# A change to a kernel

A Trainium2 kernel in Tile. Each change is traced through the code before it is run; then its result is given, and at the end why.

## The inputs

From the reference program:

~~~python
D_MODEL = 1024
BATCH = 1
SEQ = 1024
DEPTH = 2
CHUNK = 64
Q_BLOCK = 128
HEAD_DIM = 64
NEG_INF = -1e30
LN_EPS = 1e-5
RMS_EPS = 1e-6
MLA_HEADS = 8
MLA_Q_RANK = 384
MLA_KV_RANK = 256
MLA_NOPE = 64
MLA_ROPE = 32
MLA_V = 64
ROPE_THETA = 10000.0
SWA_HEADS = 8
SWA_KV_HEADS = 2
SWA_WINDOW = 128
SWA_LEFT_CHUNKS = SWA_WINDOW // CHUNK
FOX_HEADS = 8
CK_HEADS = 8
CK_LEFT_CHUNKS = 8
REL_MAX = 256
REL_TABLE = REL_MAX + CHUNK
D_FF = -(-8 * D_MODEL // (3 * 256)) * 256
DEEPNORM_ALPHA = (2 * DEPTH) ** 0.25
DEEPNORM_BETA = (8 * DEPTH) ** -0.25
AB_SPLITS = (MLA_Q_RANK, MLA_KV_RANK, MLA_ROPE, SWA_HEADS * HEAD_DIM, SWA_KV_HEADS * HEAD_DIM, SWA_KV_HEADS * HEAD_DIM)
CD_SPLITS = (FOX_HEADS * HEAD_DIM,) * 3 + (FOX_HEADS,) + (CK_HEADS * HEAD_DIM,) * 3
AB_MIX = MLA_HEADS * MLA_V + SWA_HEADS * HEAD_DIM
CD_MIX = (FOX_HEADS + CK_HEADS) * HEAD_DIM
kernel_name = 'hybrid_chunk_causal_mla_swa_fox_relpos_deepnorm'
_drawn_inputs = setup_inputs
def setup_inputs(seed: int = 0) -> dict:
    key = jax.random.key(seed)
    ks = jax.random.split(key, 20)
    ne, no = (DEPTH + 1) // 2, DEPTH // 2
    f32 = jnp.float32
    def normal(k, shape, scale):
        return jax.random.normal(k, shape, f32) * scale
    def gain(k, shape):
        return 1.0 + normal(k, shape, 0.02)
    return {
        'x': normal(ks[0], (BATCH, SEQ, D_MODEL), 1.0),
        'ab_w_in': normal(ks[1], (ne, D_MODEL, sum(AB_SPLITS)), D_MODEL ** -0.5),
        'ab_q_norm': gain(ks[2], (ne, MLA_Q_RANK)),
        'ab_w_uq': normal(ks[3], (ne, MLA_Q_RANK, MLA_HEADS * (MLA_NOPE + MLA_ROPE)), MLA_Q_RANK ** -0.5),
        'ab_kv_norm': gain(ks[4], (ne, MLA_KV_RANK)),
        'ab_w_ukv': normal(ks[5], (ne, MLA_KV_RANK, MLA_HEADS * (MLA_NOPE + MLA_V)), MLA_KV_RANK ** -0.5),
        'ab_sinks': normal(ks[6], (ne, SWA_HEADS), 0.5),
        'ab_w_out': normal(ks[7], (ne, AB_MIX, D_MODEL), DEEPNORM_BETA * AB_MIX ** -0.5),
        'cd_w_in': normal(ks[8], (no, D_MODEL, sum(CD_SPLITS)), D_MODEL ** -0.5),
        'cd_b_forget': jax.random.uniform(ks[9], (no, FOX_HEADS), dtype=f32, minval=1.0, maxval=5.0),
        'cd_rel_bias': normal(ks[10], (no, REL_TABLE, CK_HEADS), 0.2),
        'cd_w_out': normal(ks[11], (no, CD_MIX, D_MODEL), DEEPNORM_BETA * CD_MIX ** -0.5),
        'ln1_g': gain(ks[12], (DEPTH, D_MODEL)),
        'ln1_b': normal(ks[13], (DEPTH, D_MODEL), 0.02),
        'ffn_w_gate': normal(ks[14], (DEPTH, D_MODEL, D_FF), D_MODEL ** -0.5),
        'ffn_w_up': normal(ks[15], (DEPTH, D_MODEL, D_FF), D_MODEL ** -0.5),
        'ffn_w_down': normal(ks[16], (DEPTH, D_FF, D_MODEL), DEEPNORM_BETA * D_FF ** -0.5),
        'ln2_g': gain(ks[17], (DEPTH, D_MODEL)),
        'ln2_b': normal(ks[18], (DEPTH, D_MODEL), 0.02),
    }
def setup_inputs(seed=0):
    import zlib
    import numpy as np
    out = dict(_drawn_inputs(seed))
    spreads = {}
    factors = {'ab_q_norm': 8.0, 'ab_kv_norm': 8.0, 'ab_sinks': 74.785, 'cd_rel_bias': 8.0}
    for name, (base, spread) in spreads.items():
        noise = np.random.default_rng([zlib.crc32(name.encode()), seed]).standard_normal(out[name].shape)
        drawn = base * np.exp(spread * noise) if base else spread * noise
        out[name] = jnp.asarray(drawn.astype(out[name].dtype))
    for name, factor in factors.items():
        out[name] = (out[name] * factor).astype(out[name].dtype)
    return out
~~~

## The kernel

This version passes the check below. Parts that the changes do not touch are left out, as marked.

~~~python
import math
from contextlib import ExitStack
import numpy as np
import concourse.bass as bass
import concourse.tile as tile
from concourse import mybir
from concourse.masks import make_identity
from concourse._compat import with_exitstack
F32 = mybir.dt.float32
F32R = mybir.dt.float32r
AF = mybir.ActivationFunctionType
ALU = mybir.AluOpType
PSUM = bass.MemoryType.PSUM
DRAM = bass.MemoryType.DRAM
S = 1024
D = 1024
P = 128
KT = D // P
TT = S // P
HD = 64
FF = 2816
NF = FF // P
ALPHA = 4.0 ** 0.25
LN_EPS = 1e-5
RMS_EPS = 1e-6
NEG = -1e30
WC = 512
CFG = dict(gp=29, wrp=3, whp=5, sp=3, hp=3, bp=2, tp=2, pd=3, ps=2, pt=2, pv=1)
def fv(ap):
    return ap.bitcast(F32)
class Core:
    def __init__(self, ctx, tc):
        self.nc = nc = tc.nc
        self.tc = tc
        pool = lambda name, bufs, **kw: ctx.enter_context(tc.tile_pool(name=name, bufs=bufs, **kw))
        self.cp = pool("cp", 1)
        self.gp = pool("gp", CFG["gp"])
        self.wrp = pool("wrp", CFG["wrp"])
        self.whp = pool("whp", CFG["whp"])
        self.sp = pool("sp", CFG["sp"])
        self.hp = pool("hp", CFG["hp"])
        self.bp = pool("bp", CFG["bp"])
# ... lines 43 to 46 left out
        self.pd = pool("pd", CFG["pd"], space=PSUM)
        self.ps = pool("ps", CFG["ps"], space=PSUM)
        self.pt = pool("pt", CFG["pt"], space=PSUM)
# ... lines 50 to 52 left out
        self.ident = self.cp.tile([P, P], F32, name="ident")
        make_identity(nc, self.ident)
        self.mhalf = self.cp.tile([P, 1], F32, name="mhalf")
        nc.gpsimd.memset(self.mhalf, -0.5)
    def nm(self, s):
        self.n += 1
        return f"{s}_{self.n}"
    def g(self, dt=F32R):
        return self.gp.tile([P, 1024], dt, tag="g", name=self.nm("g"))
    def h(self):
        return self.hp.tile([P, 2, 1024], F32R, tag="h", name=self.nm("h"))
    def halves(self):
        h = self.h()
        return h[:, 0, :], h[:, 1, :]
    def s(self):
        return self.sp.tile([P, 1024], F32, tag="s", name=self.nm("s"))
    def t(self, tag="t"):
        return self.tp.tile([P, 512], F32, tag=tag, bufs=3 if tag == "dt" else 2, name=self.nm("t"))
    def b(self):
        return self.bp.tile([P, 1024], F32, tag="b", name=self.nm("b"))
    def m(self, w=1, tag="m"):
        return self.mp.tile([P, 8], F32, tag=tag, name=self.nm("m"))[:, 0:w]
    def psd(self):
        return self.pd.tile([P, 512], F32, tag="d", name=self.nm("pd"))
    def pss(self):
        return self.ps.tile([P, 512], F32, tag="s", name=self.nm("ps"))
    def pst(self):
        return self.pt.tile([P, 512], F32, tag="t", name=self.nm("pt"))
    def psv(self):
        return self.pv.tile([P, 512], F32, tag="v", name=self.nm("pv"))
    def split(self, hi, lo, src):
        self.nc.scalar.copy(hi, src)
        self.nc.vector.tensor_tensor(lo, src, fv(hi), op=ALU.subtract)
    def weight(self, src, cols, hl=None):
        raw = self.wrp.tile([P, WC], F32, tag="wr", name=self.nm("wr"))[:, 0:cols]
        if hl is None:
            hl = self.whp.tile([P, 2, WC], F32R, tag="wh", name=self.nm("wh"))
        hl = hl[:, :, 0:cols]
        self.nc.sync.dma_start(raw, src)
        if self.wpool:
            self.nc.scalar.copy(hl[:, 0, :], raw)
            self.nc.gpsimd.tensor_tensor(hl[:, 1, :], raw, fv(hl[:, 0, :]), op=ALU.subtract)
        else:
            self.split(hl[:, 0, :], hl[:, 1, :], raw)
        return hl
    def ftile(self, src, tile=lambda: None):
        return [self.weight(src[i], 512, tile()) for i in range(2)]
    def mm3(self, out, stat, mov, first, last):
        for i, (a, c) in enumerate(((0, 0), (0, 1), (1, 0))):
            self.nc.tensor.matmul(out, stat[a], mov[c], start=first and i == 0, stop=last and i == 2)
    def fproj(self, ws, xt, half):
        out = self.psd()
        for k in range(KT):
            hl = ws[k // 4]
            c = (k % 4) * P
            self.mm3(out, (hl[:, 0, c : c + P], hl[:, 1, c : c + P]), self.feat(xt, k, half), k == 0, k == KT - 1)
        return out
    def load_row_bcast(self, ap):
        t = self.b()
        self.nc.sync.dma_start(t, ap.partition_broadcast(P))
        return t
    def rstd(self, var, eps):
        r = self.m()
        self.nc.gpsimd.tensor_scalar(r, var, 1.0, eps, op0=ALU.mult, op1=ALU.add)
        r2 = self.m(1, "r2")
        self.nc.gpsimd.tensor_tensor(r2, r, self.mhalf, op=ALU.pow)
        return r2
    def ln_stats(self, y):
        nc = self.nc
        st = self.stp.tile([P, 2, 6], F32, tag="st", name=self.nm("st"))
        for i in range(2):
            nc.vector.bn_stats(st[:, i, :], y[:, i * 512 : i * 512 + 512])
        mv = self.m(2, "mv")
        nc.vector.bn_aggr(mv, st)
        return mv, self.rstd(mv[:, 1:2], LN_EPS)
    def ln_scale(self, y, stats, g):
        nc = self.nc
        mv, r = stats
        nm = self.m(1, "nm")
        nc.vector.scalar_tensor_tensor(nm, mv[:, 0:1], -1.0, r, op0=ALU.mult, op1=ALU.mult)
        nc.scalar.activation(y, y, AF.Identity, bias=nm, scale=r)
        nc.gpsimd.tensor_tensor(y, y, g, op=ALU.mult)
    def ln_turn(self, y, xt, tt):
        nc = self.nc
        for q in range(2):
            p = self.pst()
            for k in range(4):
                c = (q * 4 + k) * P
                nc.tensor.transpose(p[:, k * P : k * P + P], y[:, c : c + P], self.ident)
            o = slice(tt % 4 * P, tt % 4 * P + P)
            for k in range(2):
                hi, lo = (x[q * 2 + k][tt // 4][:, :, o] for x in xt)
                self.split(hi, lo, p[:, k * 256 : k * 256 + 256].rearrange("p (k c) -> p k c", k=2))
    def ln_pipe(self, y, g, b, xt, done):
        st = {}
        nc = self.nc
        n = TT if xt is not None else TT - 2
        def push(tt):
            if 0 <= tt - 1 < n:
                self.ln_scale(y[tt - 1], st[tt - 1], g)
            if tt < TT:
                st[tt] = self.ln_stats(y[tt])
            z = tt - 2
            if 0 <= z < TT:
                if z < n:
                    nc.vector.tensor_tensor(y[z], y[z], b, op=ALU.add)
                    done(z, y[z])
                if xt is not None:
                    self.ln_turn(y[z], xt, z)
            if n <= tt < TT:
                mv, r = st[tt]
                for op, s, row in ((ALU.subtract, mv[:, 0:1], g), (ALU.mult, r, b)):
                    for o in (slice(0, 512), slice(512, D)):
                        nc.vector.scalar_tensor_tensor(y[tt][:, o], y[tt][:, o], s, row[:, o], op0=op,
                                                       op1=ALU.mult if row is g else ALU.add)
                        if row is b:
                            done(tt, y[tt][:, o], o)
        return push
    def new_xt(self):
        return [[[self.g().rearrange("p (k c) -> p k c", k=2) for _ in range(2)] for _ in range(KT // 2)] for _ in range(2)]
    @staticmethod
    def feat(xt, k, half):
        return tuple(x[k // 2][half][:, k % 2, :] for x in xt)
    @staticmethod
    def feat_tt(xt, k, tt):
        o = slice(tt % 4 * P, tt % 4 * P + P)
        return tuple(x[k // 2][tt // 4][:, k % 2, o] for x in xt)
    def sums_x(self, xt):
        nc = self.nc
        r = []
        for l in range(2):
            b = lambda k, half: fv(xt[l][k][half])
            t = [(self.g() if 4 * l + i < 5 else self.s().bitcast(F32R)).rearrange("p (k c) -> p k c", k=2) for i in range(4)]
            for i, (x, z) in enumerate(((b(0, 1), b(0, 0)), (b(1, 1), fv(t[0])), (b(1, 1), b(0, 1)), (b(1, 0), fv(t[1])))):
                nc.gpsimd.tensor_tensor(t[i], x, z, op=ALU.subtract)
            r.append(t)
        return [(r[0][i], r[1][i]) for i in range(4)]
    def sums_w(self, wg, wu):
        nc = self.nc
        s = [x for _ in range(2) for x in self.b().bitcast(F32R).rearrange("p (s l c) -> s p l c", s=2, l=2)]
        k = lambda w, i: fv(w[0][:, :, i * 256 : i * 256 + 256])
        for i, (x, z, op) in enumerate(((k(wu, 0), k(wu, 1), ALU.add), (fv(s[0]), k(wg, 0), ALU.subtract),
                                        (k(wg, 0), k(wu, 0), ALU.subtract), (k(wg, 1), fv(s[1]), ALU.subtract))):
            nc.gpsimd.tensor_tensor(s[i], x, z, op=op)
        return s
    def cross(self, out, w, x, first, last):
        for i, (k, a) in enumerate(((0, 0), (0, 1), (1, 0), (1, 1))):
            self.nc.tensor.matmul(out, w[:, a, k * P : k * P + P], x[1 - a][:, k, :], start=first and i == 0, stop=last and i == 3)
    def gate_up(self, wg, wu, xt, xs):
        nc = self.nc
        ss = self.sums_w(wg, wu)
        blk = lambda w, i: w[0][:, :, i * 256 : i * 256 + 256]
        orig = lambda k, half: (xt[0][k][half], xt[1][k][half])
        def part(w, half, extra):
            p = self.psd()
            for k in range(KT):
                hl = w[k // 4]
                c = slice((k % 4) * P, (k % 4) * P + P)
                hi, lo = self.feat(xt, k, half)
                prods = ((0, hi),) if k < 4 else ((0, hi), (0, lo), (1, hi))
                for i, (a, x) in enumerate(prods):
                    nc.tensor.matmul(p, hl[:, a, c], x, start=k + i == 0, stop=extra is None and k == KT - 1 and i == 2)
            if extra is not None:
                self.cross(p, *extra, False, True)
            return p
        def single(p, w, x):
            self.cross(p, w, x, True, True)
            return p
        def add(x, z, tag):
            o = self.t(tag)
            nc.vector.tensor_tensor(o, x, z, op=ALU.add)
            return o
        def gated(g, u):
            nc.scalar.activation(g, g, AF.Silu)
            nc.vector.tensor_tensor(u, u, g, op=ALU.mult)
            return u
        m1 = self.t("dt")
        nc.scalar.copy(m1, single(self.psv(), blk(wg, 0), orig(0, 0)))
        g0 = add(part(wg, 0, (blk(wg, 1), orig(1, 0))), m1, "t")
        c21 = part(wu, 0, (blk(wu, 1), xs[3]))
        u2 = add(single(self.pst(), ss[1], xs[1]), m1, "dt")
        u3 = add(single(self.pst(), ss[2], xs[2]), u2, "dt")
        yield gated(g0, add(c21, u3, "o"))
        m5 = single(self.pst(), ss[0], xs[0])
        nc.vector.tensor_tensor(u2, m5, u2, op=ALU.add)
        nc.vector.tensor_tensor(u3, m5, u3, op=ALU.add)
        g1 = add(part(wg, 1, (ss[3], orig(1, 1))), u2, "t")
        yield gated(g1, add(part(wu, 1, None), u3, "o"))
    def swiglu_ln(self, xt, y, wgu, wd, lng, lnb, xt_next, done, open_ln):
        nc = self.nc
        xs = None
        cuts = list(range(0, NF - 4, 2)) + [NF - 4, NF]
        for c0, c1 in zip(cuts[:-1], cuts[1:]):
            hs, ds = [], []
            last = c1 == NF
            ws = {}
            plain = lambda f: f < 2 or f == NF - 1
            for f, half in [(f, half) for half in range(2) for f in (0, 1)] if c0 == 0 else [(f, half) for f in range(c0, c1) for half in range(2)]:
                if half == 0:
                    tile = (lambda: self.g().rearrange("p (l c) -> p l c", l=2)) if f == 1 else lambda: None
                    ws[f] = [self.ftile(wgu[2 * f + i], tile) for i in range(2)]
                    hs.append((self.g(), self.g()) if f == NF - 1 else self.halves())
                    if not plain(f):
                        gu = self.gate_up(*ws[f], xt, xs)
                h = hs[f - c0]
                o = slice(half * 512, half * 512 + 512)
                if plain(f):
                    pg = self.fproj(ws[f][0], xt, half)
                    sil = self.t()
                    nc.scalar.activation(sil, pg, AF.Silu)
                    pu = self.fproj(ws[f][1], xt, half)
                    hf = self.t("o")
                    nc.vector.tensor_tensor(hf, pu, sil, op=ALU.mult)
                else:
                    hf = next(gu)
                self.split(h[0][:, o], h[1][:, o], hf)
                if f == 0 and half == 0:
                    open_ln(TT)
                    open_ln(TT + 1)
            if c0 == 0:
                xs = self.sums_x(xt)
            if last:
                push = self.ln_pipe(y, self.load_row_bcast(lng), self.load_row_bcast(lnb), xt_next, done)
            for n in range(2):
                ds.append([self.weight(wd[f * P : f * P + P, n * 512 : n * 512 + 512], 512,
                                       self.g().rearrange("p (l c) -> p l c", l=2) if last and n == 1 and f >= NF - 3 else None)
                           for f in range(c0, c1)])
            for n, tt in [(n, tt) for tt in range(TT) for n in range(2)] if last else [(n, tt) for n in range(2) for tt in range(TT)]:
                o = slice(n * 512, n * 512 + 512)
                p = self.pss()
                for i in range(c1 - c0):
                    self.mm3(p, (hs[i][0][:, tt * P : tt * P + P], hs[i][1][:, tt * P : tt * P + P]),
                             (ds[n][i][:, 0], ds[n][i][:, 1]), i == 0, i == c1 - c0 - 1)
                if c0 == 0:
                    nc.vector.scalar_tensor_tensor(y[tt][:, o], y[tt][:, o], ALPHA, p, op0=ALU.mult, op1=ALU.add)
                else:
                    nc.vector.tensor_tensor(y[tt][:, o], p, y[tt][:, o], op=ALU.add)
                if last and n == 1:
                    push(tt)
        return push
class Row:
    def __init__(self, weight, pre, a, n, t, v, m):
        self.weight, self.pre, self.stages = weight, pre, (a, n, t, v, m)
def nop():
    pass
def chain(jobs):
    ready = jobs[0][0]()
    for i, (_, body) in enumerate(jobs):
        now, ready = ready, jobs[i + 1][0]() if i + 1 < len(jobs) else None
        yield from body(now)
def drain(gen):
    for _ in gen:
        pass
class Mixers(Core):
    def stream(self, groups):
        live = []
        def step(new, pump):
            if new is not None:
                live.insert(0, [new, 0])
                new.stages[0]()
            for age in (1, 2, 3, 4):
                if age == 2:
                    pump(0.5)
                for r in live:
                    if r[1] == age:
                        r[0].stages[age]()
            pump(1.0)
            for r in live:
                r[1] += 1
            while live and live[-1][1] > 4:
                live.pop()
        for make, fill, cost in groups:
            rows = make()
            total = sum(r.weight for r in rows)
            spent, due = [0.0], [0.0]
            def pump_to(x):
                while spent[0] < x:
                    c = next(fill, None)
                    if c is None:
                        spent[0] = float("inf")
                    else:
                        spent[0] += c
            for i, r in enumerate(rows):
                if i == 0:
                    r.pre()
                if i + 2 < len(rows):
                    rows[i + 2].pre()
                base, part = due[0], cost * r.weight / total
                step(r, lambda f: pump_to(base + part * f))
                due[0] = base + part
            if make is not groups[-1][0]:
                drain(fill)
        for _ in range(5):
            step(None, lambda f: None)
        drain(fill)
    def fproj_steps(self, ws, xt, half, nk, evac):
        out = self.psd()
        o = slice(half * 512, half * 512 + 512)
        for k in range(nk):
            hl = ws[k // 4]
            c = (k % 4) * P
            self.mm3(out, (hl[:, 0, c : c + P], hl[:, 1, c : c + P]), self.feat(xt, k, half), k == 0, k == nk - 1)
            if k % 2 == 1:
                yield 1.3
        evac(out, o)
        yield 0.0
    def tok_steps(self, xt, tt, ws, n, evac):
        p = self.psd()[:, 0:n]
        nk = len(ws)
        for k in range(nk):
            self.mm3(p, self.feat_tt(xt, k, tt), ws[k], k == 0, k == nk - 1)
            if k % 2 == 1:
                yield 6 * n / 2400.0
        evac(p, tt)
        yield 0.0
    def out_weights(self, wo, kts, j0, j1, tile):
        ws = []
        for j in range(j0, j1):
            n, k = j // 4, kts[j % 4]
            ws.append(self.weight(wo[k * P : k * P + P, n * 512 : n * 512 + 512], 512, tile().rearrange("p (l c) -> p l c", l=2)))
        return ws
    def out_proj(self, o_scr, x_src, ws, kts, y, push=None, more=None):
        nc = self.nc
        load = lambda tt: self.weight(o_scr[tt, :, kts[0] : kts[-1] + 1, :].rearrange("p k c -> p (k c)"), 512)
        nxt = load(0)
        if more is not None:
            ws = ws + more()
        for tt in range(TT):
            oh, nxt = nxt, load(tt + 1) if tt + 1 < TT else None
            if x_src is not None:
                nc.sync.dma_start(y[tt], x_src[tt * P : tt * P + P, :])
            for n in range(2):
                o = slice(n * 512, n * 512 + 512)
                p = self.psd()
                for i in range(4):
# ... lines 388 to 390 left out
                    if i % 2 == 1:
                        yield 1.3
                if x_src is not None:
                    nc.vector.scalar_tensor_tensor(y[tt][:, o], y[tt][:, o], ALPHA, p, op0=ALU.mult, op1=ALU.add)
                else:
                    nc.vector.tensor_tensor(y[tt][:, o], y[tt][:, o], p, op=ALU.add)
            if push is not None:
                push(tt)
    def attention_rows(self, pre, qk, bias, vt, scale, lo_kb, store):
        nc = self.nc
        rows = []
        for j in range(TT // 2):
            pair = {}
            for qi in range(2):
                rows.append(self.attention_row(pre if j + qi == 0 else nop, qk, bias, vt, scale, lo_kb, store, j, qi, pair))
        return rows
    def attention_row(self, pre, qk, bias, vt, scale, lo_kb, store, j, qi, pair):
        nc = self.nc
        i = 2 * j + qi
        first, last = lo_kb(2 * j), 2 * j + 1
        k0 = lo_kb(i)
        nkb = i - k0 + 1
        w = nkb * P
        st = {}
        def a():
            sb = st["s"] = self.s()
            cuts = [0, w] if w <= 512 else [0, ((nkb + 1) // 2) * P, w]
            m = -3.0e38
            for x, y in zip(cuts[:-1], cuts[1:]):
                p = self.pss()[:, 0 : y - x]
                qk(p, i, k0 * P + x, y - x)
# ... lines 422 to 429 left out
        def n():
            sb, rc = st["s"], self.m(1, "rc")
            nc.vector.reciprocal(rc, st["sm"])
            nc.gpsimd.tensor_scalar(sb[:, 0:w], sb[:, 0:w], rc, 1.0, op0=ALU.mult, op1=ALU.mult)
        def t():
            sb = st["s"]
            for g in range(first // 4, last // 4 + 1):
                if g not in pair:
                    pair[g] = self.h().rearrange("p l (k q) -> p l k q", q=256)
                b0, b1 = max(4 * g, k0), min(4 * g + 4, i + 1)
                z0, z1 = max(4 * g, first), min(4 * g + 4, last + 1)
                q = slice(qi * P, qi * P + P)
                for zz in ((z0, min(b0, z1)), (max(b1, z0), z1)):
                    if zz[1] > zz[0]:
                        nc.gpsimd.memset(fv(pair[g][:, :, zz[0] - 4 * g : zz[1] - 4 * g, q]), 0.0)
                if b1 <= b0:
                    continue
                tp = self.pst()
                for kb in range(b0, b1):
                    nc.tensor.transpose(tp[:, (kb - b0) * P : (kb - b0) * P + P],
                                        sb[:, (kb - k0) * P : (kb - k0) * P + P], self.ident)
                src = tp[:, 0 : (b1 - b0) * P].rearrange("p (k q) -> p k q", q=P)
                dst = slice(b0 - 4 * g, b1 - 4 * g)
                self.split(pair[g][:, 0, dst, q], pair[g][:, 1, dst, q], src)
        def v():
            pv = st["pv"] = self.psv()[:, 0:256]
            c = 0
            for kb in range(first, last + 1):
                for l in range(2):
                    nc.tensor.matmul(pv, vt(kb), pair[kb // 4][:, l, kb % 4, :], start=c == 0,
                                     stop=c == 2 * (last + 1 - first) - 1)
                    c += 1
        def m():
            self.merge(st["pv"], 256, lambda o: store(j * 256, o), scale != 1.0)
        return Row(1.0 + nkb, pre, a, n, t, v if qi else nop, m if qi else nop)
    def merge(self, pv, w, store, spare=False):
        t = self.t("t")
        self.nc.scalar.copy(t[0:HD, 0:w], pv[HD:P])
        o = self.t("o")
        if spare:
            self.nc.scalar.copy(o[0:HD, 0:w], pv[0:HD])
            self.nc.gpsimd.tensor_tensor(o[0:HD, 0:w], o[0:HD, 0:w], t[0:HD, 0:w], op=ALU.add)
        else:
            self.nc.vector.tensor_tensor(o[0:HD, 0:w], pv[0:HD], t[0:HD, 0:w], op=ALU.add)
        store(o[0:HD, 0:w])
    def o_dst(self, o_scr, kt, row, q0, nq):
        a = o_scr[q0 // P : q0 // P + nq // P, row : row + HD, kt, :]
        return a.rearrange("t p c -> p t c")
    def qk64(self, qt, ql, kt, r):
        nc = self.nc
        def f(p, i, c, w):
            q = slice(i * P, i * P + P)
            nc.tensor.matmul(p, qt[:, q], kt[:, c : c + w], start=True, stop=False)
            nc.tensor.matmul(p, ql[r : r + HD, q], kt[r : r + HD, c : c + w], start=False, stop=True)
        return f
    def pair_jobs(self, xt, wqk, i0, out, open_ln=None):
        nc = self.nc
        tiles = {}
        def q_evac(p, o):
            if "q" not in tiles:
                tiles["q"] = out["q"] = [self.g() for _ in range(3)]
            qa, qb, ql = tiles["q"]
            for t, r in ((qa, 0), (qb, HD)):
                nc.scalar.mul(t[r : r + HD, o], p[r : r + HD], 0.125)
                nc.sync.dma_start(fv(t[HD - r : P - r, o]), fv(t[r : r + HD, o]))
                nc.vector.scalar_tensor_tensor(ql[r : r + HD, o], p[r : r + HD], 0.125, fv(t[r : r + HD, o]),
                                               op0=ALU.mult, op1=ALU.subtract)
        def k_evac(p, o):
            if "k" not in tiles:
                tiles["k"] = out["k"] = [self.g() for _ in range(2)]
            for t, r in zip(tiles["k"], (0, HD)):
                nc.scalar.copy(t[r : r + HD, o], p[r : r + HD])
                nc.vector.tensor_tensor(t[HD - r : P - r, o], p[r : r + HD], fv(t[r : r + HD, o]), op=ALU.subtract)
        def body(evac):
            def f(ws):
                for half in range(2):
                    yield from self.fproj_steps(ws, xt, half, KT, evac)
            return f
        if open_ln is not None:
            def both(ws):
                for half in range(2):
                    yield from self.fproj_steps(ws[0], xt, half, KT, q_evac)
                    yield from self.fproj_steps(ws[1], xt, half, KT, k_evac)
                    if half == 0:
                        open_ln(TT)
                        open_ln(TT + 1)
            return [(lambda: (self.ftile(wqk[i0]), self.ftile(wqk[i0 + 1])), both)]
        return [(lambda: self.ftile(wqk[i0]), body(q_evac)), (lambda: self.ftile(wqk[i0 + 1]), body(k_evac))]
    def v_jobs(self, xt, load, out):
        def evac(p, tt):
            if tt % 4 == 0:
                for q in range(2):
                    out.setdefault(q, []).append(self.g().rearrange("p (t h d) -> p t h d", t=4, h=2))
            for q in range(2):
                t = out[q][tt // 4][:, tt % 4]
                self.split(t[:, :, 0:HD], t[:, :, HD:P], p[:, q * P : q * P + P].rearrange("p (h d) -> p h d", d=HD))
        def body(ws):
            for tt in range(TT):
                yield from self.tok_steps(xt, tt, ws, 256, evac)
        return [(load, body)]
    def v_weights(self, src, nchunk):
        ws = [self.weight(src[i], 512) for i in range(nchunk)]
        return [(w[:, 0, c : c + 256], w[:, 1, c : c + 256]) for w in ws for c in (0, 256)]
    def mixer_cd(self, xt, wqk, wv, wf, bf, relb, o_scr, c_scr, out_early, open_ln):
# ... lines 534 to 536 left out
        def proj(n):
            jobs = []
            if n % 2 == 0:
                g = n // 2
                jobs += self.v_jobs(xt, lambda: self.v_weights(wv[g * 4 : g * 4 + 4], 4), vs[g])
            return self.pair_jobs(xt, wqk, 2 * n, qk[n], open_ln if n == 0 else None) + jobs
        def gate(w):
            st["cq"] = self.forget_gate(xt, w, bf, c_scr)
            yield 0.0
        first = proj(0)
        drain(chain(first[:1] + [(lambda: self.weight(wf, 64), gate)] + first[1:]))
        def make(n):
            def rows():
                typ, pair = n // 4, n % 4
                r = []
                for hh in range(2):
                    head = pair * 2 + hh
                    bt = {}
                    if typ == 0:
                        def pre(bt=bt, head=head):
                            bt[0] = self.b()
                            nc.sync.dma_start(bt[0], c_scr[head : head + 1, :].partition_broadcast(P))
                        bias = self.fox_bias(bt, st["cq"], head)
                        lo = lambda i: 0
                    else:
                        def pre(bt=bt, head=head):
                            bt[0] = self.b()
                            nc.sync.dma_start(bt[0][:, 0:640], relb[head])
                            nc.gpsimd.memset(bt[0][0:HD, 576:640], NEG)
                            nc.gpsimd.memset(bt[0][HD:P, 0:HD], NEG)
                        bias = lambda i, c, w, rest, bt=bt: bt[0][:, 640 - rest : 640 - rest + w]
                        lo = lambda i: max(0, i - 4)
                    vt = lambda kb, v=vs[n // 2][pair % 2], hh=hh: v[kb // 4][:, kb % 4, hh, :]
                    dst = lambda q0, o, kt=typ * 4 + pair, hh=hh: nc.sync.dma_start(
                        self.o_dst(o_scr, kt, hh * HD, q0, 256), o.rearrange("p (t c) -> p t c", c=P))
                    r += self.attention_rows(pre, self.qk64(qk[n]["q"][hh], qk[n]["q"][2], qk[n]["k"][hh], hh * HD),
                                             bias, vt, 1.0, lo, dst)
                return r
            return rows
        cost = lambda n: 34.0 if n == 7 else 20.8 + (20.8 if n % 2 == 1 else 0.0)
        self.stream([(make(n), chain(proj(n + 1)) if n < 7 else out_early(), cost(n)) for n in range(8)])
    def fox_bias(self, bt, cq, head):
        nc = self.nc
        def f(i, c, w, rest):
            t = self.t("dt")[:, 0:w]
            if c + w < (i + 1) * P:
                nc.scalar.activation(t, bt[0][:, c : c + w], AF.Identity, bias=cq[:, i, head : head + 1], scale=-1.0)
            else:
                nc.gpsimd.tensor_scalar(t, bt[0][:, c : c + w], -1.0, cq[:, i, head : head + 1], op0=ALU.mult, op1=ALU.add)
                nc.gpsimd.affine_select(out=t[:, w - P : w], in_=t[:, w - P : w], pattern=[[-1, P]],
                                        compare_op=ALU.is_ge, fill=NEG, base=0, channel_multiplier=1)
            return t
        return f
    def forget_gate(self, xt, w, bf, c_scr):
        nc = self.nc
        z = self.cp.tile([P, 8, 8], F32, name="fz")
        bfb = self.cp.tile([P, 8], F32, name="bfb")
        nc.sync.dma_start(bfb, bf.partition_broadcast(P))
        fT = self.s()
        for half in range(2):
# ... lines 597 to 601 left out
        for tt in range(TT):
            nc.tensor.transpose(t[:, tt * 8 : tt * 8 + 8], fT[0:8, tt * P : tt * P + P], self.ident[0:8, 0:8])
        nc.vector.tensor_tensor(z, t[:, 0:64].rearrange("p (t h) -> p t h", h=8),
                                bfb.unsqueeze(1).to_broadcast([P, 8, 8]), op=ALU.add)
        zf = z.rearrange("p t h -> p (t h)")
        mn, u, tq = (self.t(x)[:, 0:64] for x in ("t", "o", "dt"))
        nc.vector.tensor_scalar(mn, zf, 0.0, 1.0, op0=ALU.min, op1=ALU.mult)
        nc.vector.scalar_tensor_tensor(u, mn, 2.0, zf, op0=ALU.mult, op1=ALU.subtract)
        nc.scalar.activation(u, u, AF.Exp)
        nc.vector.tensor_scalar(tq, u, 1.0, 2.0, op0=ALU.mult, op1=ALU.add)
        r = self.cp.tile([P, 64], F32, name="fr")
# ... lines 613 to 615 left out
        acc = self.cp.tile([P, 64], F32, name="facc")
        nc.gpsimd.memset(acc, 1.0 / 19)
        for n in (17, 15, 13, 11, 9, 7, 5, 3, 1):
            nc.vector.tensor_tensor(acc, acc, tq, op=ALU.mult)
# ... lines 620 to 623 left out
        for half in range(2):
            p = self.pst()
            for i in range(4):
                nc.tensor.transpose(p[0:8, i * P : i * P + P], z[:, half * 4 + i, :], self.ident)
            nc.scalar.copy(lf[0:8, half * 512 : half * 512 + 512], p[0:8])
        ones = self.s()
        nc.gpsimd.memset(ones[0:8], 1.0)
        cT = self.s()
        nc.vector.tensor_tensor_scan(cT[0:8], ones[0:8], lf[0:8], 0.0, op0=ALU.mult, op1=ALU.add)
        nc.sync.dma_start(c_scr, cT[0:8])
        cq = self.cp.tile([P, 8, 8], F32, name="cq")
        t = self.pst()
        for tt in range(TT):
            nc.tensor.transpose(t[:, tt * 8 : tt * 8 + 8], cT[0:8, tt * P : tt * P + P], self.ident[0:8, 0:8])
        nc.vector.tensor_copy(cq, t[:, 0:64].rearrange("p (t h) -> p t h", h=8))
        return cq
    def swa_kv(self, xt, wqs, sinks, w):
        nc = self.nc
        sk = self.cp.tile([P, 8], F32, name="sk")
        nc.sync.dma_start(sk, sinks.partition_broadcast(P))
        nsk = self.cp.tile([P, 8], F32, name="nsk")
        nc.vector.tensor_scalar(nsk, sk, -1.0, 1.0, op0=ALU.mult, op1=ALU.mult)
        kk, kl = [self.g() for _ in range(2)], self.g()
        for half in range(2):
            o = slice(half * 512, half * 512 + 512)
            p = self.fproj(w, xt, half)
            for v in range(2):
                r = slice(v * HD, v * HD + HD)
                nc.scalar.copy(kk[v][r, o], p[r])
                nc.scalar.copy(kk[v][HD - v * HD : P - v * HD, o], p[r])
                nc.vector.tensor_tensor(kl[r, o], p[r], fv(kk[v][r, o]), op=ALU.subtract)
        w = self.ftile(wqs[1])
        vf = self.s()
        for half in range(2):
            nc.scalar.copy(vf[:, half * 512 : half * 512 + 512], self.fproj(w, xt, half))
        vs = [self.g().rearrange("p (t d) -> p t d", d=P) for _ in range(2)]
        for q in range(2):
            t = self.pst()
            for i in range(4):
                c = (q * 4 + i) * P
                nc.tensor.transpose(t[:, i * P : i * P + P], vf[:, c : c + P], self.ident)
            tv = t.rearrange("p (t d) -> p t d", d=P)
            for v in range(2):
# ... lines 667 to 669 left out
    def swa_q_jobs(self, g, xt, wqs, out):
        nc = self.nc
        hr, lr = slice(g * HD, g * HD + HD), slice(HD - g * HD, P - g * HD)
        def evac(pr):
            def f(p, o):
                if len(out) < 2 * pr + 2:
                    out.extend(self.g() for _ in range(2))
                for z in range(2):
                    t = out[pr * 2 + z]
                    pz = p[z * HD : z * HD + HD]
                    nc.scalar.mul(t[hr, o], pz, 0.125)
                    nc.vector.scalar_tensor_tensor(t[lr, o], pz, 0.125, fv(t[hr, o]), op0=ALU.mult, op1=ALU.subtract)
            return f
        def body(pr):
            def f(ws):
                for half in range(2):
                    yield from self.fproj_steps(ws, xt, half, KT, evac(pr))
            return f
        return [(lambda pr=pr: self.ftile(wqs[2 + g * 2 + pr]), body(pr)) for pr in range(2)]
    def swa_rows(self, g, qs, swab, o_scr):
        bt = {}
        def pre():
            bt[0] = self.b().rearrange("p (h k) -> p h k", k=256)
            self.nc.sync.dma_start(bt[0], swab[g])
        return [self.swa_row(g, i, qs, bt, pre if i == 0 else nop, o_scr) for i in range(TT)]
    def swa_row(self, g, i, qs, bt, pre, o_scr):
# ... lines 696 to 704 left out
        def a():
            sb = st["s"] = self.s().rearrange("p (h k) -> p h k", k=256)
            mx = self.m(4, "mx")
            for hp in range(2):
                p = self.pss().rearrange("p (h k) -> p h k", k=256)
                for z in range(2):
                    h = hp * 2 + z
                    nc.tensor.matmul(p[:, z, 0:kw], qs[h][:, q], kk[g][:, ks], start=True, stop=False)
                    nc.tensor.matmul(p[:, z, 0:kw], qs[h][zr, q], kl[zr, ks], start=False, stop=True)
                for z in range(2):
                    h = hp * 2 + z
# ... lines 716 to 725 left out
        def n():
            sb, es, sm, rc = st["s"], st["es"], st["sm"], self.m(4, "rc")
            nc.vector.tensor_tensor(sm, sm, es, op=ALU.add)
            nc.vector.reciprocal(rc, sm)
            for h in range(4):
                nc.gpsimd.tensor_scalar(sb[:, h, 0:kw], sb[:, h, 0:kw], rc[:, h : h + 1], 1.0, op0=ALU.mult, op1=ALU.mult)
        def t():
            sb = st["s"]
            pt = st["pt"] = self.h().rearrange("p l (k c) -> p l k c", c=512)
            for kb in range(nkb):
                tp = self.pst()
                for h in range(4):
                    nc.tensor.transpose(tp[:, h * P : h * P + P], sb[:, h, kb * P : kb * P + P], self.ident)
                self.split(pt[:, 0, kb, :], pt[:, 1, kb, :], tp)
        def v():
            pv = st["pv"] = self.psv()
            for kb in range(nkb):
                for l in range(2):
                    nc.tensor.matmul(pv, vs[g][:, k0 + kb, :], st["pt"][:, l, kb, :],
                                     start=kb + l == 0, stop=kb == nkb - 1 and l == 1)
        def m():
            def store(o):
                ov = o.rearrange("d (a b q) -> d b a q", a=2, b=2)
                for par in range(2):
                    nc.sync.dma_start(o_scr[i, par * HD : par * HD + HD, 4 + g * 2 : 6 + g * 2, :], ov[:, par])
            self.merge(st["pv"], 512, store)
        return Row(1.0, pre, a, n, t, v, m)
    def latent_jobs(self, xt, wcq, wkv, rope_t, cq_scr, kv_scr, kr_scr):
        nc = self.nc
        tab = self.cp.tile([P, 2, 8, 16], F32, name="ropet")
        nc.sync.dma_start(tab, rope_t)
        def weights(src, cols):
            hl = [self.weight(src[k], cols, None if k < 4 else self.g().rearrange("p (l c) -> p l c", l=2)) for k in range(KT)]
            return [(w[:, 0], w[:, 1]) for w in hl]
        def kv_evac(p, tt):
            kp = self.t("dt")
            nc.gpsimd.memset(kp[:, 0:P], 0.0)
            x1, x2 = p[:, 256:272], p[:, 272:288]
            cs, sn = tab[:, 0, tt, :], tab[:, 1, tt, :]
            a = lambda i: kp[:, 128 + i * 16 : 144 + i * 16]
            for i, (x, f) in enumerate(((x1, cs), (x2, sn), (x1, sn), (x2, cs))):
                nc.vector.tensor_tensor(a(i), x, f, op=ALU.mult)
            for dst in (16, 64):
                nc.vector.tensor_tensor(kp[:, dst : dst + 16], a(0), a(1), op=ALU.subtract)
                nc.vector.tensor_tensor(kp[:, dst + 32 : dst + 48], a(2), a(3), op=ALU.add)
            self.rms_store(p[:, 0:256], 256, kv_scr[tt])
            pend.append((kp, tt))
            if len(pend) > 1:
                kr_out()
        def kr_out():
            kp, tt = pend.pop(0)
            t = self.pst()[:, 0:P]
            nc.tensor.transpose(t, kp[:, 0:P], self.ident)
            kt = self.t("o").bitcast(F32R).rearrange("p (l c) -> p l c", l=2)[:, :, 0:P]
            self.split(kt[:, 0], kt[:, 1], t)
            for l in range(2):
                nc.sync.dma_start(kr_scr[l, :, tt * P : tt * P + P], fv(kt[:, l]))
        pend = []
        def cq_body(ws):
            for tt in range(TT):
                yield from self.tok_steps(xt, tt, ws, 384, lambda p, tt: self.rms_store(p, 384, cq_scr[tt]))
        def kv_body(ws):
            for tt in range(TT):
                yield from self.tok_steps(xt, tt, ws, 288, kv_evac)
            kr_out()
        return [(lambda: weights(wcq, 384), cq_body), (lambda: weights(wkv, 288), kv_body)]
    def rms_store(self, p, n, dst):
        nc = self.nc
        c = self.t("dt")[:, 0:n]
        ss = self.m(1, "ss")
        nc.scalar.activation(c, p, AF.Square, accum_out=ss)
        r = self.m()
        nc.gpsimd.tensor_scalar(r, ss, 1.0 / n, RMS_EPS, op0=ALU.mult, op1=ALU.add)
        r2 = self.m(1, "r2")
        nc.gpsimd.tensor_tensor(r2, r, self.mhalf, op=ALU.pow)
        nc.vector.tensor_scalar(c, p, r2, 1.0, op0=ALU.mult, op1=ALU.mult)
        nc.sync.dma_start(dst, c)
    def mla(self, cq_scr, kv_scr, kr_scr, qr_scr, gains, wuq, wuk, wuv, rope_f, o_scr):
        nc = self.nc
        gn = self.cp.tile([P, 5], F32, name="gains")
        nc.sync.dma_start(gn, gains)
        zb = self.cp.tile([P, 640], F32, name="zb")
        nc.gpsimd.memset(zb, 0.0)
        nc.gpsimd.memset(zb[0:HD, 576:640], NEG)
        qk, vs = [{} for _ in range(4)], [{} for _ in range(2)]
        st = {}
        def prep():
# ... lines 813 to 817 left out
            for tt in range(TT):
# ... lines 819 to 821 left out
                for ct, n, off in ((cqt, 3, 0), (ckt, 2, 3)):
                    t = self.psd()
                    for k in range(n):
                        nc.tensor.transpose(t[:, k * P : k * P + P], c[:, (off + k) * P : (off + k + 1) * P], self.ident)
                    for k in range(n):
                        gk = gn[:, off + k : off + k + 1]
                        tk = t[:, k * P : k * P + P]
                        hi, lo = self.feat_tt(ct, k, tt)
                        nc.scalar.mul(hi, tk, gk)
                        nc.vector.scalar_tensor_tensor(lo, tk, gk, fv(hi), op0=ALU.mult, op1=ALU.subtract)
                    yield 0.11 * n
            cs, sn = self.g(F32), self.g(F32)
# ... lines 834 to 836 left out
            for half in range(2):
                pp = []
                for i in range(2):
                    yield from self.fproj_steps(w[i], cqt, half, 3, lambda p, o: pp.append(p))
                o = slice(half * 512, half * 512 + 512)
                for r, (a, b, op) in enumerate(((cs, sn, ALU.subtract), (sn, cs, ALU.add))):
                    uv = self.g(F32)
                    u, v = uv[:, 0:512], uv[:, 512:1024]
# ... lines 845 to 849 left out
                    for l in range(2):
                        nc.sync.dma_start(qr_scr[l, r, :, o], fv(hl[:, l * 512 : l * 512 + 512]))
        def pair_jobs(n):
            def body(key, nk, rope):
                def f(w):
                    ct = st["c" + key]
                    dst = qk[n][key] = [[self.g() for _ in range(2)] for _ in range(2)]
                    rope(dst)
                    def evac(p, o):
                        for z in range(2):
                            r = slice(z * HD, z * HD + HD)
                            self.split(dst[z][0][r, o], dst[z][1][r, o], p[r])
                    for half in range(2):
                        yield from self.fproj_steps([w], ct, half, nk, evac)
                return f
            def q_rope(d):
                for l in range(2):
                    for r in range(2):
                        src = qr_scr[l, r, n * 32 : n * 32 + 32, :]
                        nc.sync.dma_start(fv(d[0][l][HD + r * 32 : HD + r * 32 + 32, :]), src)
                        nc.sync.dma_start(fv(d[1][l][r * 32 : r * 32 + 32, :]), src)
            def k_rope(d):
                for l in range(2):
                    nc.sync.dma_start(fv(d[0][l][HD:P, :]), kr_scr[l, HD:P, :])
                    nc.sync.dma_start(fv(d[1][l][0:HD, :]), kr_scr[l, 0:HD, :])
            jobs = [(lambda: self.weight(wuq[n], 384), body("q", 3, q_rope)), (lambda: self.weight(wuk[n], 256), body("k", 2, k_rope))]
            if n % 2 == 0:
                g = n // 2
                def v_body(ws):
                    return self.v_jobs(st["ck"], None, vs[g])[0][1](ws)
                jobs.append((lambda: self.v_weights(wuv[g : g + 1], 1), v_body))
            return jobs
        def make(n):
            def rows():
                r = []
                for hh in range(2):
                    def f(p, i, c, w, q=qk[n]["q"][hh], k=qk[n]["k"][hh]):
                        self.mm3(p, (q[0][:, i * P : i * P + P], q[1][:, i * P : i * P + P]),
                                 (k[0][:, c : c + w], k[1][:, c : c + w]), True, True)
                    bias = lambda i, c, w, rest: zb[:, 640 - w : 640] if rest == w else zb[:, 0:w]
                    vt = lambda kb, v=vs[n // 2][n % 2], hh=hh: v[kb // 4][:, kb % 4, hh, :]
                    dst = lambda q0, o, hh=hh: nc.sync.dma_start(self.o_dst(o_scr, n, hh * HD, q0, 256),
                                                                 o.rearrange("p (t c) -> p t c", c=P))
                    r += self.attention_rows(nop, f, bias, vt, 96.0 ** -0.5, lambda i: 0, dst)
                return r
            return rows
        return prep, pair_jobs, make
    def mixer_ab(self, xt, w0, a, scr, o_scr, out_early):
# ... lines 898 to 903 left out
        def fill0():
            yield from chain(self.latent_jobs(xt, a["ab_cq"], a["ab_kv"], a["rope_t"], cq_scr, kv_scr, kr_scr)
                             + self.swa_q_jobs(1, xt, a["ab_f"], q1))
        def fill1():
            yield from prep()
            yield from chain(pair_jobs(0))
        groups = [(lambda: self.swa_rows(0, q0, a["swab"], o_scr), fill0(), 76.0),
                  (lambda: self.swa_rows(1, q1, a["swab"], o_scr), fill1(), 38.0)]
        for n in range(4):
            groups.append((make(n), chain(pair_jobs(n + 1)) if n < 3 else out_early(), (13.0, 18.2, 13.0, 34.0)[n]))
        self.stream(groups)
@with_exitstack
def tile_hybrid_trunk(ctx, tc, x, xT, ab_f, ab_cq, ab_kv, uq, uk, uv, gains, sinks, ab_wo, cd_f, cd_v, cd_wf, bf, relb, cd_wo,
# ... lines 917 to 919 left out
    scr = lambda name, shape: c.dp.tile(shape, F32, name=name)
    xt = c.new_xt()
    a = dict(ab_f=ab_f, ab_cq=ab_cq, ab_kv=ab_kv, uq=uq, uk=uk, uv=uv, gains=gains, sinks=sinks, swab=swab, rope_t=rope_t, rope_f=rope_f)
    w0 = c.ftile(ab_f[0])
    for half in range(2):
# ... lines 925 to 932 left out
    for layer in range(layers):
# ... lines 934 to 938 left out
        def out_early(y=y, o_scr=o_scr, x_src=x_src, wo=wo, early=early, late=late, late_ws=late_ws):
            y[:] = [c.g(F32) for _ in range(TT)]
            yield from c.out_proj(o_scr, x_src, c.out_weights(wo, early, 0, 8, c.g), early, y)
            late_ws.extend(c.out_weights(wo, late, 0, 5, c.g))
# ... lines 943 to 946 left out
        xt = c.new_xt()
# ... lines 948 to 957 left out
        open_ln = c.swiglu_ln(xt, y, wgu[layer], wd[layer], ln2g[layer], ln2b[layer], nxt, done, push)
        x_src = None if nxt is None else x_scr
        xt = nxt
    open_ln(TT)
    open_ln(TT + 1)
def _ftiles(w):
    k, f = w.shape
    n = max(1, k // 512)
    return w.reshape(n, k // P // n, P, f // P, P).transpose(3, 0, 2, 1, 4).reshape(f // P, n, P, k // n)
def _rows(w, per):
    k, f = w.shape
    return w.reshape(k // P // per, per, P, f).transpose(0, 2, 1, 3).reshape(k // P // per, P, per * f)
def _layout(i):
# ... lines 971 to 1002 left out
    for n in ("ln1_g", "ln1_b", "ln2_g", "ln2_b"):
        r[n.replace("_", "")] = a[n][:, None, :]
    r["wgu"] = np.stack([np.stack([_ftiles(a["ffn_w_gate"][l]), _ftiles(a["ffn_w_up"][l])], 1).reshape(2 * NF, 2, P, 512) for l in range(2)])
    r["wd"] = a["ffn_w_down"]
    d = 128 + np.arange(P)[:, None] - np.arange(256)[None, :]
    sl = np.exp2(-np.arange(1, 9, dtype=f32)).astype(f32)
    bias = -sl[:, None, None] * np.abs(d).astype(f32)
    rr, ss = np.arange(P)[:, None], np.arange(256)[None, :]
    ok = np.where(rr < 64, ss < 192, ss >= 64)
    bias = np.where(ok, bias, f32(NEG)).astype(f32)
    r["swab"] = bias.reshape(2, 4, P, 256).transpose(0, 2, 1, 3)
# ... lines 1014 to 1017 left out
    r["rope_f"] = np.stack([np.tile(t.T, (8, 1)) for t in (cos, sin)])
    return r
_ARGS = ["x", "xT", "ab_f", "ab_cq", "ab_kv", "uq", "uk", "uv", "gains", "sinks", "ab_wo", "cd_f", "cd_v", "cd_wf", "bf", "relb",
         "cd_wo", "ln1g", "ln1b", "wgu", "wd", "ln2g", "ln2b", "swab", "rope_t", "rope_f"]
def kernel(**inputs):
# ... lines 1023 to 1027 left out
    for name in _ARGS:
        v = np.ascontiguousarray(lay[name])
        arrays[f"in_{name}"] = v
        args.append(nc.dram_tensor(f"in_{name}", v.shape, mybir.dt.from_np(v.dtype), kind="ExternalInput").ap())
    args.append(nc.dram_tensor("out_x", (S, D), F32, kind="ExternalOutput").ap())
# ... lines 1033 to 1037 left out
~~~

## The check

Each version is built for the chip and then run in the instruction-level simulator with its race detector on. The run must end, and the outputs must be finite and agree with the reference within bounds. A version can fail by a data race, a semaphore race, a deadlock, NaN or inf, wrong values, a read of memory that it has not written, or a refusal by the build. The simulator fills memory that was never written with NaN and refuses most reads of bytes that still belong to an earlier tile. Tile gives a tile its slot at its first write; tiles of one tag take their slots in the order in which the code first writes them, while other ready work may be reordered; a deadlock over slots is found when the kernel is built.

## Change 1, to the kernel above

~~~diff
--- before.py
+++ after.py
@@ -186,30 +186,40 @@
             for i, (x, z) in enumerate(((b(0, 1), b(0, 0)), (b(1, 1), fv(t[0])), (b(1, 1), b(0, 1)), (b(1, 0), fv(t[1])))):
                 nc.gpsimd.tensor_tensor(t[i], x, z, op=ALU.subtract)
             r.append(t)
-        return [(r[0][i], r[1][i]) for i in range(4)]
-    def sums_w(self, wg, wu):
+        t = [x for u in self.halves() for x in u.rearrange("p (k c) -> k p c", k=2)]
+        b = lambda k, half: fv(xt[1][2][half][:, k, :])
+        for i, (x, z) in enumerate(((b(0, 1), b(0, 0)), (b(1, 1), fv(t[0])), (b(1, 1), b(0, 1)), (b(1, 0), fv(t[1])))):
+            nc.gpsimd.tensor_tensor(t[i], x, z, op=ALU.subtract)
+        return [(r[0][i], r[1][i], t[i]) for i in range(4)]
+    def sums_w(self, wg, wu, more):
         nc = self.nc
         s = [x for _ in range(2) for x in self.b().bitcast(F32R).rearrange("p (s l c) -> s p l c", s=2, l=2)]
+        t = list(self.t().bitcast(F32R).rearrange("p (s c) -> s p c", s=4)) if more else [None] * 4
         k = lambda w, i: fv(w[0][:, :, i * 256 : i * 256 + 256])
-        for i, (x, z, op) in enumerate(((k(wu, 0), k(wu, 1), ALU.add), (fv(s[0]), k(wg, 0), ALU.subtract),
-                                        (k(wg, 0), k(wu, 0), ALU.subtract), (k(wg, 1), fv(s[1]), ALU.subtract))):
-            nc.gpsimd.tensor_tensor(s[i], x, z, op=op)
-        return s
+        h = lambda w, i: fv(w[1][:, 0, i * P : i * P + P])
+        for r, k in ((s, k), (t, h))[0 : 1 + more]:
+            for i, (x, z, op) in enumerate(((k(wu, 0), k(wu, 1), ALU.add), (fv(r[0]), k(wg, 0), ALU.subtract),
+                                            (k(wg, 0), k(wu, 0), ALU.subtract), (k(wg, 1), fv(r[1]), ALU.subtract))):
+                nc.gpsimd.tensor_tensor(r[i], x, z, op=op)
+        return list(zip(s, t))
     def cross(self, out, w, x, first, last):
-        for i, (k, a) in enumerate(((0, 0), (0, 1), (1, 0), (1, 1))):
-            self.nc.tensor.matmul(out, w[:, a, k * P : k * P + P], x[1 - a][:, k, :], start=first and i == 0, stop=last and i == 3)
-    def gate_up(self, wg, wu, xt, xs):
-        nc = self.nc
-        ss = self.sums_w(wg, wu)
-        blk = lambda w, i: w[0][:, :, i * 256 : i * 256 + 256]
-        orig = lambda k, half: (xt[0][k][half], xt[1][k][half])
+        prods = [(w[0][:, a, k * P : k * P + P], x[1 - a][:, k, :]) for k in range(2) for a in range(2)]
+        if w[1] is not None:
+            prods.append((w[1], x[2]))
+        for i, (a, b) in enumerate(prods):
+            self.nc.tensor.matmul(out, a, b, start=first and i == 0, stop=last and i == len(prods) - 1)
+    def gate_up(self, wg, wu, xt, xs, more):
+        nc = self.nc
+        ss = self.sums_w(wg, wu, more)
+        blk = lambda w, i: (w[0][:, :, i * 256 : i * 256 + 256], w[1][:, 0, i * P : i * P + P] if more else None)
+        orig = lambda k, half: (xt[0][k][half], xt[1][k][half], xt[1][2][half][:, k, :])
         def part(w, half, extra):
             p = self.psd()
             for k in range(KT):
                 hl = w[k // 4]
                 c = slice((k % 4) * P, (k % 4) * P + P)
                 hi, lo = self.feat(xt, k, half)
-                prods = ((0, hi),) if k < 4 else ((0, hi), (0, lo), (1, hi))
+                prods = ((0, hi),) if k < 4 else ((0, hi), (1, hi)) if more and k < 6 else ((0, hi), (1, hi), (0, lo))
                 for i, (a, x) in enumerate(prods):
                     nc.tensor.matmul(p, hl[:, a, c], x, start=k + i == 0, stop=extra is None and k == KT - 1 and i == 2)
             if extra is not None:
@@ -253,7 +263,7 @@
                     ws[f] = [self.ftile(wgu[2 * f + i], tile) for i in range(2)]
                     hs.append((self.g(), self.g()) if f == NF - 1 else self.halves())
                     if not plain(f):
-                        gu = self.gate_up(*ws[f], xt, xs)
+                        gu = self.gate_up(*ws[f], xt, xs, f < NF - 2)
                 h = hs[f - c0]
                 o = slice(half * 512, half * 512 + 512)
                 if plain(f):
~~~

### Trace

1. Hunks in order.
   - `sums_x`: one extra tile through `self.halves()` (pool `hp`, tag "h"), four [128,512] pieces. It holds four more GpSimd subtractions over `xt[1][2][half]`. Each result becomes a 3-tuple.
   - `sums_w`: new argument `more`. It takes one "t" tile, cut in four [128,128] pieces, for sums of `w[1][:, 0, ...]`, and returns pairs.
   - `cross`: product list of 4 or 5 entries, with flags by list length.
   - `gate_up`: `blk` gives a pair and `orig` a triple. `prods` in `part` has 1, 2 or 3 entries.
   - `swiglu_ln`: passes `f < NF - 2`.

2. Shapes in `sums_x`. `h()` is [128,2,1024], so each half is [128,1024]. `"p (k c) -> k p c"` with k=2 iterates to [128,512], and two halves give four. Source `xt[1][2][half][:, k, :]` is [128,512] as well. Sources are SBUF `g` tiles and outputs SBUF, so GpSimd is legal; it touches no PSUM. t[0] is written before t[1] and t[1] before t[3], the same order as the list that reads them. Rebinding `t` comes after `r.append(t)`, so the earlier lists survive in `r`.

3. Shapes in `sums_w`. The "t" tile is [128,512]; s=4 gives [128,128]. `h(w, i)` is `w[1][:, 0, i*P : i*P+P]`, also [128,128]. The tuple `((s, k), (t, h))` is built before the loop rebinds `k`, and neither lambda refers to the other name. `[0 : 1 + more]` takes 2 pairs for True and 1 for False. With False, `t` is `[None] * 4` and is never indexed by the loop. `zip(s, t)` yields four pairs.

4. Is the arithmetic complete? `feat(xt, k, half)` reads `x[k // 2][half][:, k % 2, :]`, so `xt[1][2][half][:, k, :]` is the low part of feature blocks 4 and 5. In `part`, block k uses `w[k // 4]` at column (k%4)*128, so `w[1][:, 0, 0:128]` is the high weight of block 4 and 128:256 that of block 5. The fifth product in `cross` is therefore high weight times low feature for blocks 4 and 5.
   - `part` with `more` drops exactly that: for k=4,5 `((0, hi), (1, hi))` remains. That is high-high and low-high.
   - For k=6,7 all three remain, reordered only.
   - For k<4 high-high alone remains, with the cross terms in the block products as before.
   Without `more`, k=4..7 have three products and `cross` has four. Each term is counted once.

5. Do the block sums still form the 2x2 product? Take A11,A12 for `wg` blocks 0,1, A21,A22 for `wu`, and B for features by half. The weight sums are s0=A21+A22, s1=s0-A11, s2=A11-A21, s3=A12-s1. The feature sums are t0=B12-B11, t1=B22-t0, t2=B22-B12, t3=B21-t1. The new lists use the identical operand order for blocks 4 (index 0) and 5 (index 1). Pairings in `gate_up`:
   - `ss[1]` with `xs[1]`, `ss[2]` with `xs[2]`, `ss[0]` with `xs[0]`.
   - `blk(wu,1)` with `xs[3]`, `ss[3]` with `orig(1,1)`.
   - `blk(wg,0)`, `blk(wg,1)` with `orig(0,0)`, `orig(1,0)`.
   For the second `wu` half, C22 = m1 + s1t1 + s2t2 + s0t0. That is u3 after `m5`, so `part(wu, 1, None)` rightly carries no extra. Expanding, A11·B11 + s1t1 + s2t2 + s0t0 gives A21·B12 + A22·B22. The identity holds for the fifth product too, since it is a plain sum of blocks. The new products are low-feature sized, so rounding their sums to F32R costs only a small part of an already small correction.

6. PSUM flags. `single`: start at i=0, stop at i=4 (`more`) or 3. `part` with extra: start at k+i==0, then `cross(..., False, True)` stops on its last. `part` without extra: at k=7 `prods` has three entries in both modes, so `i == 2` exists and stop is given. k=1 with i=0 gives 1, hence one start only. The PSUM page of the Trainium skill says the first matmul of a group clears the bits over its bank; each group has its own tile, so none clears another's.

7. Tag "h", with three slots: can a long-lived tile starve the rest? `xs` is first written in chunk 0 after the tiles of f=0 and f=1, and takes the third slot. That slot's earlier attention owner has all its readers earlier in the code.
   - Chunk c0=2: f=2 and f=3 take the slots of f=0 and f=1 after chunk 0's down-projection matmuls. Those need nothing from f=2.
   - Middle chunk c0=10: same, two tiles plus `xs`.
   - Last chunk: `cuts` ends 16, 18, 22, so f=18..21. f=21 uses two `g` tiles, which leaves f=18, 19, 20 for "h". f=18 and 19 take the two circulating slots, and f=20 needs the `xs` slot.
   Does anything read the `xs` tile at or after f=20? `f < NF - 2` is 20 < 20, False, so `w[1]` is None and `x[2]` is untouched. The last readers are f=19's matmuls, all traced before f=20's split. This is where the condition `f < NF - 2` closes the cycle.

8. Tag "t", two slots: W (the sums), g0, g1 for each f. W at f=2 follows f=1's `sil`, which `hf` consumes. g0 takes the other slot. g1 needs one: g0 is finished by the first `gated`, whose product goes to the "o" tile. Were g1 to get W's slot instead, W's last reader is `part(wg, 1, (ss[3], orig(1, 1)))`, the very input of g1's add, so that wait also ends. W at f=3 then needs either W or g0 of f=2, both done; g0 at f=3 needs at most g1 of f=2, read by the second `gated`. At f=20 no W exists, and f=21's `sil` follows normally. No cycle.

9. Other lifetimes. `w[1]` of both weights was already read by `part` through half 1, so the earlier GpSimd read does not lengthen its life. "b" still has two tiles per f. `xt[1][2]` is read through f=21 by `fproj`. No pool or bank grows. Cross-engine order GpSimd to TensorE on the new tiles is a tracked dependency on tile accesses.

10. Operands of the new matmul: stationary [128,128] and moving [128,512], both F32R in SBUF, starting at partition 0. Output is 512 fp32, one bank. The Trainium skill's TensorE page gives 128×512 as the moving limit. In `blk`, `w[1][:, 0, ...]` is written by `split` or `weight` before use.

11. Left-out lines in `__init__` (the `tp` pool and others) are not needed: the slot counts come from `t()` and `CFG`. Weighing: no missing or doubled term, no slot cycle, no unwritten read was found. The riskiest new access is the feature-sum tile held in "h" through the whole feed-forward block; `self.gate_up(*ws[f], xt, xs, f < NF - 2)` closes it by ending its reads before f=20 needs the slot. The forecast is that the version passes.

Verdict before the run: it passes the check (chance of passing: 91 in 100).

### Result

The version passed the check.

## Why change 1 passed

A near version deadlocked:

~~~text
DeadlockException: Deadlock detected!
Tile g_1541_6759 (needed by I-6764, InstTensorTensor from kernel.py::203) is waiting for a slot of tag 'g' of pool 'gp' (bufs=29); all of that tag's slots are held by g_1090_4751, g_1091_4752, g_1092_4753, g_1093_4754, g_1094_4755, g_1095_4756, g_1096_4757, g_1097_4758, g_1335_5729, g_1336_5730, g_1337_5731, g_1338_5732, g_1339_5733, g_1340_5734, g_1341_5735, g_1342_5736, g_1343_5737, g_1344_5738, g_1345_5739, g_1346_5740, g_1347_5741, g_1348_5742, g_1349_5743, g_1350_5744, g_1497_6567, g_1498_6568, g_1499_6569, g_1500_6570, g_1501_6575.
[cut]
~~~

From that version to this one:

~~~diff
--- before.py
+++ after.py
@@ -195,5 +195,5 @@
         nc = self.nc
         s = [x for _ in range(2) for x in self.b().bitcast(F32R).rearrange("p (s l c) -> s p l c", s=2, l=2)]
-        t = list(self.g()[:, 0:512].rearrange("p (s c) -> s p c", s=4)) if more else [None] * 4
+        t = list(self.t().bitcast(F32R).rearrange("p (s c) -> s p c", s=4)) if more else [None] * 4
         k = lambda w, i: fv(w[0][:, :, i * 256 : i * 256 + 256])
         h = lambda w, i: fv(w[1][:, 0, i * P : i * P + P])
~~~

Completeness holds: the low-feature product dropped from `part` for k=4,5 returns once, as the fifth product in `cross`. The weakest place is where the new weight sums live. The passing version writes them to `self.t().bitcast(F32R)`, tag "t", two slots.

The near version used `self.g()`. Its message lists 29 holders with bufs=29: g_1090 to g_1097 are eight, likely the `y` tiles; g_1335 to g_1350 are sixteen, likely `xt` from `new_xt`; g_1497 to g_1501 are five, matching `self.g() if 4 * l + i < 5` in `sums_x`. 8 + 16 + 5 = 29. `y` and `xt` serve the rest of the block, and the five sums are read by later `gate_up` calls, including the one that is waiting. So g_1541, needed by an InstTensorTensor, likely the first new weight-sum subtraction or addition, can never get a slot.

Tag "t" has no such residents. `sil`, g0 and g1 are all short-lived, and the sums' last reader, `part(wg, 1, (ss[3], orig(1, 1)))`, produces the input of g1's add. The "h" tile is closed too: `f < NF - 2` ends its reads at f=19, before f=20 needs that slot. The deciding rule, a tile waiting for a slot whose holders have later readers that need that tile or work behind it, comes from the message and the code.

On a chip. No chip run of this version is shown, and a pass in the simulator leaves that open.

The trace in hindsight. Step 8 decided it: with two "t" slots, the sums, g0 and g1 each wait only on tiles whose readers come earlier. Step 7 closed the other new resident, the "h" tile: f=20 is the first to need its slot, and f=19 the last to read it. The "g" pool was not counted in the trace; this version adds nothing to it, and the near version's message shows it full at 29. Step 11 set the left-out `tp` lines aside; `t()` prints `bufs=3 if tag == "dt" else 2`, so no guess was needed. The pass settles the slot doubts on "t" and "h", and that the block sums agree with the reference within bounds.

To carry over. When a change adds a temporary tile inside a loop, count the tag's long-lived holders against its bufs first: a tag whose slots are all held by tiles with later reads in that loop that need the new tile, directly or through work behind it, cannot give even one, while a tag of short-lived tiles can.
